# A change to a kernel

A Trainium2 kernel in raw Bass. Each change is traced through the code before it is run; then its result is given, and at the end why.

## The inputs

From the reference program:

~~~python
D_MODEL = 1024
BATCH = 1
SEQ = 256
DEPTH = 2
CTX_LEN = 256
GRID_W = 64
MLA_HEADS = 8
MLA_NOPE = 64
MLA_ROPE = 32
MLA_V = 64
MLA_QK = MLA_NOPE + MLA_ROPE
Q_LORA = 768
KV_LORA = 256
NA_HEADS = 8
NA_DIM = 64
NA_KH = 8
NA_KW = 16
D_FF = 4 * D_MODEL
N_BRANCH = 2
ROPE_BASE = 10000.0
ROPE_PAIRS = MLA_ROPE // 4
EPS = 1e-6
Q_BLOCK = 128
OFF_CQ = N_BRANCH * D_MODEL
OFF_CKV = OFF_CQ + Q_LORA
OFF_KR = OFF_CKV + KV_LORA
OFF_NA = OFF_KR + MLA_ROPE
IN_COLS = OFF_NA + 3 * NA_HEADS * NA_DIM
N_MEM = 256
GROUP_WIDTH = 512
D_MIX = 4 * GROUP_WIDTH
NORM_EPS = 1e-6
RET_HEADS = 4
RET_HEAD_DIM = 128
RET_CHUNK = 128
SSD_HEADS = 8
SSD_HEAD_DIM = 64
SSD_GROUPS = 2
SSD_STATE = 128
SSD_CONV = 4
SSD_CHUNK = 128
SSD_BC = SSD_GROUPS * SSD_STATE
SSD_CONV_DIM = GROUP_WIDTH + 2 * SSD_BC
SSD_NORM_GROUP = GROUP_WIDTH // SSD_GROUPS
DT_MIN = 1e-3
DT_MAX = 1e-1
A_INIT_MIN = 1.0
A_INIT_MAX = 16.0
SB_HEADS = 4
SB_HEAD_DIM = 128
SB_BLOCK = 128
MEM_HEADS = 4
MEM_HEAD_DIM = 128
def setup_inputs(seed=0):
    out = dict(first_inputs(seed))
    for name, value in second_inputs(seed + 1).items():
        if name != "x":
            out[name + "_2"] = value
    return out
def setup_inputs(seed=0):
    import zlib
    import numpy as np
    out = dict(_drawn_inputs(seed))
    spreads = {}
    factors = {'g_qa': 8.0,
     'g_mla_q': 8.0,
     'g_mla_k': 8.0,
     'g_na_q': 8.0,
     'g_na_k': 8.0,
     'rpb': 8.0,
     'pre_norm_g_2': 2.781,
     'post_norm_g_2': 4.782,
     'conv_b_2': 4.294,
     'd_skip_2': 200.0,
     'ssd_norm_g_2': 18.338,
     'mem_norm_g_2': 8.0}
    for name, (base, spread) in spreads.items():
        noise = np.random.default_rng([zlib.crc32(name.encode()), seed]).standard_normal(out[name].shape)
        drawn = base * np.exp(spread * noise) if base else spread * noise
        out[name] = jnp.asarray(drawn.astype(out[name].dtype))
    for name, factor in factors.items():
        out[name] = (out[name] * factor).astype(out[name].dtype)
    return out
~~~

## The kernel

This version passes the check below. Parts that the changes do not touch are left out, as marked.

~~~python
from contextlib import ExitStack
import numpy as np
import concourse.bass as bass
from concourse import mybir
F32 = mybir.dt.float32
ALU = mybir.AluOpType
ACT = mybir.ActivationFunctionType
AXX = mybir.AxisListType.X
P = 128
D, L, T, TC = 1024, 2, 256, 256
KT = D // P
TT = T + TC
QL, KVL, NH, NOPE, ROPE, VD = 768, 256, 8, 64, 32, 64
QK = NOPE + ROPE
ND = 64
FF = 4 * D
EPS = 1e-6
RING, SLOT = 5, 2048
BANKS = 8
W2 = 384
GRID, KW, KH = 64, 16, 8
# ... lines 22 to 27 stand in the diff
F32R = mybir.dt.float32r
RAW = 3
C_CQ, C_CKV, C_KR, C_NA = 2 * D, 2 * D + QL, 2 * D + QL + KVL, 2 * D + QL + KVL + ROPE
(O_RQ, O_RK, O_RV, O_RG, O_XBC, O_Z, O_DT, O_SQ, O_SK, O_SV, O_SG, O_MQ, O_MG, _) = np.cumsum(
# ... lines 32 to 41 stand in the diff
        for i in range(2):
            add(("ckv", l, i), "w_in", l, 0, KT, range(C_CKV + P * i, C_CKV + P * i + P))
        add(("kr", l), "w_in", l, 0, KT, range(C_KR, C_KR + ROPE))
        for which, c0 in (("nq", C_NA), ("nk", C_NA + 512)):
            for i in range(4):
# ... lines 47 to 55 stand in the diff
            add(("ada", l + 1, j), "w_ada", l + 1, 0, KT, range(256 * j, 256 * j + 256))
        for n in range(KT):
# ... lines 58 to 61 left out
            add(("g2", l, n), "w_in", l, 0, KT, range(D + P * n, D + P * n + P))
# ... lines 63 to 75 left out
        for which, c0, n in (("xbc", O_XBC, 8), ("rq", O_RQ, 4), ("rk", O_RK, 4), ("sq", O_SQ, 4),
                             ("sk", O_SK, 4), ("mq", O_MQ, 4)):
            for i in range(n):
                add((which, l, i), "w_in_2", l, 0, KT, range(c0 + P * i, c0 + P * i + P))
        for which, c0 in (("rv", O_RV), ("sv", O_SV)):
# ... lines 81 to 88 left out
def weight_chunks():
    chunks, place = [], {}
# ... lines 91 to 95 left out
        place[e[0]] = (len(chunks) - 1, chunks[-1][1], e[4], len(e[5]))
# ... lines 97 to 101 left out
    for i, (entries, _) in enumerate(chunks):
# ... lines 103 to 112 left out
def columns(sizes):
    at, out = 0, {}
# ... lines 115 to 118 left out
PARAMS, NPARAMS = columns([
# ... lines 120 to 127 left out
def program(nc, dram, numbers):
    chunks, place = weight_chunks()
    ctx = ExitStack()
    with ctx:
        def sb(name, shape):
            return ctx.enter_context(nc.sbuf_tensor(name, shape, F32))
        sems, count, seen, rings, turn, freed = {}, {}, {}, {}, {}, {}
        def sem(name):
            if name not in sems:
                sems[name] = ctx.enter_context(nc.semaphore(name))
                count[name] = 0
            return sems[name]
        def signal(name, *key, by=1):
            s = sem(name)
            count[name] += by
            assert (name, *key) not in seen, (name, *key)
            seen[(name, *key)] = count[name]
            return s, by
        def event(name, *key):
            assert not numbers or (name, *key) in numbers, (name, *key)
            return sem(name), numbers.get((name, *key), 1)
# ... lines 149 to 158 left out
        def chunk_used(i):
            return numbers.get(("chunk_used", i), ("none",))
# ... lines 161 to 166 left out
        ring = sb("ring", [P, RING, SLOT])
        h_at = ring_at + 4 * RING * SLOT
        h = sb("h", [P, KT, TT])
        wide_at = h_at + 4 * KT * TT
        wide = sb("wide", [P, 16384])
        assert nc.sbuf_base == wide_at + 4 * 16384
        x = sb("x", [P, KT, TT])
        sq_all = sb("sq", [P, 4, TT])
        rs_all = sb("rs", [P, 2, TT])
        tmp_all = sb("tmp", [P, 4, TT])
        par = sb("par", [P, NPARAMS])
        con = sb("con", [P, NCONST])
        mod_ctx = sb("mod_ctx", [P, L, 48])
        amp = sb("amp", [P, 2, KT, 2])
        silc = sb("silc", [P, 3, 16])
        gq = sb("gq", [P, 4])
        lowrank = sb("lowrank", [P, 4096])
        yT = sb("yT", [P, KT, TT])
# ... lines 185 to 190 stand in the diff
        h_parts = part("h_parts", [P, 2, KT, TT], wide_at)
        b_parts = part("b_parts", [P, 2, KT, TT], wide_at + 4 * 8192)
        slots = ring_slots(chunks)
# ... lines 194 to 198 left out
        def p(name, l=None):
            a, b = PARAMS[name]
            n = (b - a) // L if l is not None else b - a
            return par[:, a + (l or 0) * n:a + (l or 0) * n + n]
        def mod(l, s):
            return mod_ctx[:, l, :] if s else p("b_ada", l)
# ... lines 205 to 207 left out
        cq = lowrank[:, 0:3072].rearrange("p (k t) -> p k t", k=6)
        ckv = lowrank[:, 3072:4096].rearrange("p (k t) -> p k t", k=2)
        bias = lowrank[:, :].rearrange("p (q h k) -> p q h k", q=2, h=NH)
        yg = lowrank[:, :].rearrange("p (k t) -> p k t", k=KT)
        mq = wide[:, 0:4096].rearrange("p (h t) -> p h t", h=NH)
# ... lines 213 to 218 stand in the diff
        x2 = x[:, :, TC:TT]
        h2 = h[:, :, 0:T]
        memn = h[:, :, T:TT]
        mem = wide[:, 0:2048].rearrange("p (k t) -> p k t", k=KT)
        conv_in = wide[:, 2048:2048 + 8 * T].rearrange("p (i t) -> p i t", i=8)
        at = 2048 + 8 * T
        xbc = wide[:, at:at + 2048].rearrange("p (i t) -> p i t", i=8)
        at += 2048
        heads2, vals2 = {}, {}
        for name in ("rq", "rk", "sq", "sk", "mq", "memk"):
            heads2[name] = wide[:, at:at + 1024].rearrange("p (h t) -> p h t", h=4)
            at += 1024
        for name in ("rv", "sv", "memv", "xs"):
            vals2[name] = wide[:, at:at + 1024].rearrange("p (t e) -> p t e", t=2)
            at += 1024
        assert at <= 16384
# ... lines 235 to 266 left out
        block = ctx.enter_context(nc.Block())
        @block.tensor
        def _(pe):
# ... lines 270 to 272 left out
            def weights(*key):
                i, off, nk, w = place[key]
                if i != used["chunk"]:
                    used["chunk"] = i
                    pe.wait_ge(*event(f"weights_in{slots[i][1]}", i))
                used["open"].add(i)
                return ring[:, slots[i][1], off:off + nk * w].rearrange("p (k w) -> p k w", k=nk)
            def split_linear(ps, key, parts, t0, ready):
                i, off, nk, w = place[key]
# ... lines 282 to 285 left out
                w_hi, w_lo = (w_parts[slots[i][3]][:, a, off:off + nk * w].rearrange("p (k w) -> p k w", k=nk)
                              for a in range(2))
                for k in range(nk):
                    if ready:
                        pe.wait_ge(*event(*ready, k))
                    hi, lo = parts[:, 0, k, t0:TT], parts[:, 1, k, t0:TT]
                    pe.matmul(ps, w_hi[:, k, :], hi, start=k == 0, stop=False)
                    pe.matmul(ps, w_hi[:, k, :], lo, start=False, stop=False)
                    mm = pe.matmul(ps, w_lo[:, k, :], hi, start=False, stop=k == nk - 1)
                return mm
# ... lines 296 to 302 stand in the diff
                for k in range(nk):
                    if ready:
                        pe.wait_ge(*event(*ready, k))
                    mm = pe.matmul(out, w[:, k, :], src(k), start=first and k == 0, stop=last and k == nk - 1)
# ... lines 307 to 339 left out
            def softmax_attention(g, n, nk, score, value, until="y_copied", between=None):
                for u in range(n + 2):
# ... lines 342 to 346 left out
                    if u >= 2:
                        pe.wait_ge(*event("probs", g, u - 2))
                        ps = next_bank(g, "T", u - 2, until=("probT", g, u - 2))
                        for k in range(nk):
# ... lines 351 to 355 left out
            def one_value(g, hd, value, until):
                pe.wait_ge(*event("probT", g, 2 * hd + 1))
# ... lines 358 to 364 stand in the diff
                        mm = pe.matmul(ps[0:2, 0:256], silc[:, 2, 2 * k:2 * k + 2], w[:, k, :],
                                       start=k == 0, stop=k == KT - 1)
                    full(mm, "ada", l, j)
                if j:
                    ps = next_bank("adaT", l, j - 1, until=("mod", l, j - 1))
                    row = given("tmp", ("ada", l, j - 1))
                    pe.wait_ge(*event("ada_copied", l, j - 1))
                    for i in range(2):
                        mm = pe.transpose(ps[:, 2 * i:2 * i + 2], row[0:2, P * i:P * i + P], ident[0:2, 0:2])
                    full(mm, "adaT", l, j - 1)
            pe.wait_ge(*event("con_in"))
            for l in range(L):
                t0 = q0(l)
# ... lines 378 to 384 stand in the diff
                    for i in range(n):
                        ps = next_bank(name, l, i, until=("copied", name, l, i))
# ... lines 387 to 389 left out
                full(linear(ps[NOPE:QK, :], weights("kr", l), lambda k: h[:, k, :]), "kr", l, 0)
                sum_squares("cq", l, 6, cw)
                sum_squares("ckv", l, 2, TT)
                for name, c0 in (("nq", t0), ("nk", 0)):
# ... lines 394 to 409 left out
                        value_tile("nv", l, l, lambda k: h[:, k, :], i // 4, i % 4)
# ... lines 411 to 426 left out
                for gi, (gname, qs, ks, vs, rows, qcol, nk, _) in enumerate(groups(l)):
                    def score(ps, u):
# ... lines 429 to 433 left out
                        else:
                            pe.wait_ge(*event("normed", ("nk", 3), l, 0))
                        return pe.matmul(ps[:, 0:P * nk], qs[r, a, q:q + P], ks[r, a, 0:P * nk], start=True, stop=True)
                    def value(ps, hd):
                        for i, t in [(0, t) for t in range(4)] + ([(1, t) for t in range(4)] if gname[0] == "n" else []):
                            pe.wait_ge(*event("v_copied", "mv" if gname[0] == "m" else "nv", l, i, t))
# ... lines 440 to 448 left out
                for g in groups(l):
                    pe.wait_ge(*event("y_copied", (g[0], l), NH - 1))
# ... lines 451 to 474 left out
            for lw in range(L):
# ... lines 476 to 592 left out
                def mem_value(ps, hd):
                    for k in range(2):
                        pe.wait_ge(*event("v_copied", "memv", l, hd // 2, k))
                        mm = pe.matmul(ps[:, 0:T], vals2["memv"][:, k, P * hd:P * hd + P], probT[:, hd % 2, k, :],
# ... lines 597 to 606 left out
        @block.sync
        def _(sp):
            sp.dma_start(par[:, :], dram["par"]).then_inc(*signal("par_in", by=16))
            sp.dma_start(con[:, :], dram["con"]).then_inc(*signal("con_in", by=16))
            sp.dma_start(x[:, :, :], dram["x"]).then_inc(*signal("x_in", by=16))
# ... lines 612 to 625 stand in the diff
            sp.dma_start(dram["out"], x2).then_inc(*signal("result_stored", by=16))
            sp.wait_ge(*event("result_stored"))
        @block.gpsimd
        def _(pool):
            for l in range(L):
                pool.wait_ge(*event("psum_full", "mq", l, NH - 1))
                pool.dma_start(bias[:, :, :, :], dram["bias"][l]).then_inc(*signal("bias_in", l, by=16))
            pool.wait_ge(*event("psum_full", "out", L - 1, KT - 1))
            pool.dma_start(con2, dram["con2"]).then_inc(*signal("con2_in", by=16))
            pool.wait_ge(*event("psum_full", "ff2", L - 1, NG - 1, KT - 1))
            pool.dma_start(mem, dram["mem"]).then_inc(*signal("mem_in", by=16))
        @block.scalar
        def _(act):
            def rms(name, l, n, rows, w, used):
                r = take(act, "rs", (name, l), used)[0:rows, 0:w]
                act.wait_ge(*event("psum_full", "ss", name, l))
                act.activation(r, bank(("ss", name, l))[0:rows, 0:w], ACT.Ln, bias=eps[0:rows, :], scale=1.0 / n).then_inc(*signal("rs_log", name, l))
                act.wait_ge(*event("rs_log", name, l))
                act.activation(r, r, ACT.Exp, scale=-0.5).then_inc(*signal("rs", name, l))
            def square(name, l, k, n, src, rows=slice(0, P), kr=False):
# ... lines 646 to 650 left out
                act.activation(s[rows, 0:src.shape[-1]], src, ACT.Square).then_inc(*signal("squared", name, l, k))
# ... lines 652 to 654 left out
            def modulation(l, j):
                if j < ADA:
                    row = take(act, "tmp", ("ada", l, j), ("psum_full", "adaT", l, j))
                    act.wait_ge(*event("psum_full", "ada", l, j))
                    act.activation(row[0:2, 0:256], bank(("ada", l, j))[0:2, 0:256], ACT.Copy).then_inc(*signal("ada_copied", l, j))
            def softmax(g, n, w, between=None):
                for u in range(n + 2):
                    if u < n:
                        e = take(act, "prob", (g, u), ("psum_full", g, "T", u))
                        act.wait_ge(*event("neg_max", g, u))
                        act.activation(e[:, 0:w], bank((g, "S", u))[:, 0:w], ACT.Exp, bias=stat[:, u % 4, 0:1],
                                           accum_out=stat[:, u % 4, 1:2]).then_inc(*signal("exp", g, u))
                        if between:
                            between(u)
                    if u >= 2:
# ... lines 670 to 673 left out
                        act.activation(probT[:, (v // 2) % 2, 0:w // P, P * (v % 2):P * (v % 2) + P],
                                           bank((g, "T", v))[:, 0:w].rearrange("p (k q) -> p k q", q=P), ACT.Copy).then_inc(*signal("probT", g, v))
            split_next = {"at": 0}
            def split_weights(key, l):
                for i in range(split_next["at"], place[key][0] + 2):
                    split, slot, _, pair, before = slots[i]
                    split_next["at"] = i + 1
                    if not split:
                        continue
# ... lines 683 to 692 stand in the diff
                    act.activation(w_parts[pair][:, 0, 0:size], ring[:, slot, 0:size], ACT.Copy).then_inc(*signal("w_hi", i))
            act.preload_act_table_set("natural_log_exp_and_others")
            act.wait_ge(*event("par_in"))
            act.activation(silc[:, 0, :], p("c"), ACT.Exp, scale=-1.0).then_inc(*signal("c_exp"))
            act.wait_ge(*event("con_in"))
            act.wait_ge(*event("x_in"))
            for l in range(L):
                t0 = q0(l)
                cw = TT - t0
                def norm(name, c0, base):
# ... lines 703 to 706 left out
                    rms(name, l, D, P, TT - c0, ("scaled", name, l, KT - 1))
                    if name == "n2":
                        for k in range(KT):
# ... lines 710 to 713 left out
                            for s in ((1, 0) if c0 == 0 else (0,)):
                                cols = slice((1 - s) * TC, (1 - s) * TC + TC)
                                ins = act.activation(h_parts[:, 0, k, cols], r[:, cols], ACT.Identity,
                                                     bias=mod(l, s)[:, base + k:base + k + 1])
                            ins.then_inc(*signal("h_hi", name, l, k))
                        return
                    for k in range(KT):
                        act.wait_ge(*event("scaled", name, l, k))
                        for s in ((1, 0) if c0 == 0 else (0,)):
                            cols = slice((1 - s) * TC, (1 - s) * TC + TC)
                            ins = act.activation(h[:, k, cols], h[:, k, cols], ACT.Identity,
                                                 bias=mod(l, s)[:, base + k:base + k + 1])
                        ins.then_inc(*signal("h", name, l, k))
# ... lines 727 to 735 stand in the diff
                        square(name, l, i, n, heads1[name][:, i, c0:TT])
                act.wait_ge(*event("copied", "kr", l, 0))
                act.activation(krope[NOPE:QK, 1, :], krope[NOPE:QK, 0, :], ACT.Square).then_inc(*signal("kr_squared", l))
                rms("cq", l, QL, P, cw, ("normed", "cq", l, 5))
                rms("ckv", l, KVL, P, TT, ("normed", "ckv", l, 1))
                for name, c0 in (("nq", t0), ("nk", 0)):
# ... lines 742 to 747 left out
                for i in range(NH + 1):
                    if i < NH:
# ... lines 750 to 764 left out
                for gi, (gname, _, _, _, _, _, nk, _) in enumerate(groups(l)):
                    if gname == "na":
                        act.wait_ge(*event("psum_full", ("mla" if l else "mlac", l), "Y", NH - 1))
                        act.wait_ge(*event("psum_full", "nv", l, 1, 3))
# ... lines 769 to 776 left out
                for k in range(KT):
                    act.wait_ge(*event("y_copied", last, NH - 1))
                    act.activation(b_parts[:, 0, k, t0:TT], yT[:, k, t0:TT], ACT.Copy).then_inc(*signal("b_hi", "y", l, k))
                for n in range(KT):
                    split_weights(("g1", l, n), l)
                    for name, other in (("g1", "mo"), ("g2", "no")):
# ... lines 783 to 785 left out
                        act.activation(e[:, 0:cw], bank((name, l, n))[:, 0:cw], ACT.Exp, scale=-1.0).then_inc(*signal("gate_exp", name, l, n))
# ... lines 787 to 818 left out
            for lw in range(L):
# ... lines 820 to 829 left out
                act.activation(delta[:, 2, :], delta[:, 1, :], ACT.Exp).then_inc(*signal("dt_exp", l))
                act.wait_ge(*event("dt_exp", l))
                act.activation(delta[:, 3, :], delta[:, 2, :], ACT.Ln, bias=one).then_inc(*signal("dt_log", l))
                act.activation(delta[:, 5, 0:8], p("a_log", lw), ACT.Exp).then_inc(*signal("a_exp", l))
                for i in range(8):
                    e = take(act, "tmp", ("conv", l, i), ("xbc", l, i))
                    act.wait_ge(*event("conv", l, i))
                    act.activation(e[:, 0:T], xbc[:, i, :], ACT.Exp, scale=-1.0).then_inc(*signal("conv_exp", l, i))
                for name in ("sq", "sk", "mq"):
                    for i in range(4):
                        act.wait_ge(*event("psum_full", name, l, i))
                        act.activation(heads2[name][:, i, :], bank((name, l, i))[:, 0:T], ACT.Copy,
                                           scale=float(P) ** -0.5 if name == "mq" else 1.0).then_inc(*signal("copied2", name, l, i))
# ... lines 843 to 846 left out
                def gate_exp(n):
# ... lines 848 to 850 left out
                    act.activation(e[:, 0:T], bank(("gate", l, i))[:, 0:T], ACT.Exp, scale=-1.0).then_inc(*signal("gate_exp2", l, i))
                for t in range(2):
                    copy_values("xs", l, 0, t, vals2["xs"][:, t, :], ("xsT", l, t))
                for hd in range(8):
# ... lines 855 to 857 left out
                    act.activation(e[:, 0:W2], bank(("seg", l, hd))[:, 0:W2], ACT.Exp).then_inc(*signal("seg_exp", l, hd))
# ... lines 859 to 871 left out
                for hd in range(6):
                    if hd < 4:
# ... lines 874 to 876 left out
                        act.activation(s2[:, 0:W2], s2[:, 0:W2], ACT.Exp).then_inc(*signal("sb_exp", l, hd))
                        act.wait_ge(*event("sb_exp", l, hd))
                        act.activation(s[:, 0:W2], s2[:, 0:W2], ACT.Ln, bias=one).then_inc(*signal("sb_log", l, hd))
                        gate_exp(12 + hd)
                    if hd > 1:
                        z = given("work", ("sb_logit", l, hd - 2))[:, 0:W2]
                        act.wait_ge(*event("sb_tail", l, hd - 2))
                        act.activation(z, z, ACT.Exp).then_inc(*signal("sb_w", l, hd - 2))
# ... lines 885 to 890 left out
        def _(dve):
            steps = [0]
            def then(ins):
                steps[0] += 1
                ins.then_inc(*signal("vector_step", steps[0]))
                dve.wait_ge(*event("vector_step", steps[0]))
# ... lines 897 to 899 left out
            def add_square(name, l, k, w):
                s, before = (given("sq", (name, l, j))[:, 0:w] for j in (k, k - 1))
# ... lines 902 to 906 left out
                dve.tensor_tensor(s, s, before, ALU.add).then_inc(*signal("square_used", name, l, k - 1))
# ... lines 908 to 933 left out
            def split_weights(key):
                for i in range(split_next["at"], place[key][0] + 2):
                    split, slot, _, pair, _ = slots[i]
                    split_next["at"] = i + 1
# ... lines 938 to 941 left out
                    dve.tensor_tensor(w_parts[pair][:, 1, 0:size], ring[:, slot, 0:size],
                                      w_parts[pair][:, 0, 0:size].bitcast(F32), ALU.subtract).then_inc(*signal("w_lo", i))
            def low_part(parts, k, src, cols, name, *key):
                dve.wait_ge(*event(f"{name}_hi", *key, k))
                dve.tensor_tensor(parts[:, 1, k, cols], src, parts[:, 0, k, cols].bitcast(F32),
                                  ALU.subtract).then_inc(*signal(f"{name}_lo", *key, k))
            dve.wait_ge(*event("par_in"))
            dve.wait_ge(*event("c_exp"))
            then(dve.tensor_scalar(silc[:, 1, :], silc[:, 0, :], 1.0, None, ALU.add))
            then(dve.reciprocal(silc[:, 0, :], silc[:, 1, :]))
# ... lines 952 to 957 stand in the diff
                    return
                a = bank(("adaT", l, j))[:, 0:4].rearrange("p (n s) -> p n s", s=2)
                dve.wait_ge(*event("psum_full", "adaT", l, j))
                for s in (1, 0):
                    ins = dve.tensor_tensor(mod(l, s)[:, 2 * j:2 * j + 2], a[:, :, s], p("b_ada", l)[:, 2 * j:2 * j + 2],
                                            ALU.add)
                ins.then_inc(*signal("mod", l, j))
            for l in range(L):
                t0 = q0(l)
                cw = TT - t0
                def norm(name, c0, which):
                    dve.wait_ge(*event("rs", name, l))
                    r = given("rs", (name, l))
                    for k in range(KT):
                        for s in ((1, 0) if c0 == 0 else (0,)):
                            cols = slice((1 - s) * TC, (1 - s) * TC + TC)
                            ins = dve.scalar_tensor_tensor(h[:, k, cols], x[:, k, cols], amp[:, which, k, s:s + 1],
                                                           r[:, cols.start - c0:cols.stop - c0], ALU.mult, ALU.mult)
                        ins.then_inc(*signal("scaled", name, l, k))
# ... lines 977 to 1001 stand in the diff
                for name, c0 in (("nq", t0), ("nk", 0)):
                    gain = gq[:, 2 + l:3 + l] if name == "nq" else p("g_na_k", l)
                    for i in range(5):
                        if i < 4:
                            copy(name, l, i, heads1[name][:, i, c0:TT])
                        if i:
# ... lines 1008 to 1013 stand in the diff
                dve.wait_ge(*event("kr_squared", l))
                dve.tensor_tensor(e, bank(("krot", l))[NOPE:QK, 0:T], c("sin")[NOPE:QK, :], ALU.mult).then_inc(*signal("krot_sin", l))
                then(dve.tensor_tensor(kr, kr, c("cos")[NOPE:QK, :], ALU.mult))
                dve.wait_ge(*event("krot_sin", l))
                then(dve.tensor_tensor(kr, kr, e, ALU.add))
                for i in range(NH + 1):
                    if i < NH:
                        r = slice(NOPE * (i % 2), NOPE * (i % 2) + NOPE)
                        dve.wait_ge(*event("psum_full", "mk", l, i // 2))
                        dve.tensor_copy(mk[0:NOPE, i, :], bank(("mk", l, i // 2))[r, :]).then_inc(*signal("copied", "mk", l, i))
                    if i:
                        v = i - 1
                        dve.wait_ge(*event("rs", ("mk", v), l))
                        r = given("rs", (("mk", v), l))
# ... lines 1028 to 1035 stand in the diff
                        scale_norm(("mq", v), l, 0, mq[0:QK, v, t0:TT], gq[0:QK, l:l + 1], slice(0, QK), cw, (("mq", v), l))
                    if i > 1:
                        v = i - 2
                        e = krope[NOPE:QK, 0, T * (v % 2):T * (v % 2) + T]
                        q = mq[NOPE:QK, v, TC:TT]
                        dve.wait_ge(*event("psum_full", "qrot", l, v))
                        dve.tensor_tensor(e, bank(("qrot", l, v))[NOPE:QK, 0:T], c("sin")[NOPE:QK, :], ALU.mult).then_inc(*signal("q_sin", l, v))
# ... lines 1043 to 1048 stand in the diff
                        dve.wait_ge(*event("psum_full", (gname, l), "Y", hd))
                        dve.tensor_copy(yT[r, y0 + hd // 2, qcol:qcol + T], bank(((gname, l), "Y", hd))[r, 0:T]).then_inc(*signal("y_copied", (gname, l), hd))
                    if gname == "na":
# ... lines 1052 to 1057 left out
                    softmax((gname, l), 2 * NH, P * nk, gname == "na", y_out, next_modulation)
                split_weights(("g1", l, 0))
                for k in range(KT):
                    dve.wait_ge(*event("b_hi", "y", l, k))
                    ins = dve.tensor_tensor(b_parts[:, 1, k, t0:TT], yT[:, k, t0:TT],
                                            b_parts[:, 0, k, t0:TT].bitcast(F32), ALU.subtract)
                    ins.then_inc(*(signal("b_lo", "y", l, k) if k < 4 else signal("b_lo", "y4", l, k - 4)))
# ... lines 1065 to 1078 left out
                def residual(n, base, done, *key):
                    dve.wait_ge(*event("psum_full", *key))
                    for s in ((1, 0) if t0 == 0 else (0,)):
                        cols = slice((1 - s) * TC, (1 - s) * TC + TC)
                        ins = dve.scalar_tensor_tensor(
                            x[:, n, cols], bank(key)[:, cols.start - t0:cols.stop - t0],
                            mod(l, s)[:, base + n:base + n + 1], x[:, n, cols], ALU.mult, ALU.add)
                    ins.then_inc(*signal(done, *key[1:]))
# ... lines 1087 to 1092 left out
                for k in range(KT + 1):
                    if k < KT:
                        r = take(dve, "raw", ("n2", l, k), ("h_lo", "n2", l, k))
                        for s in ((1, 0) if t0 == 0 else (0,)):
                            cols = slice((1 - s) * TC, (1 - s) * TC + TC)
                            ins = dve.scalar_tensor_tensor(
                                r[:, cols], x[:, k, cols], amp[:, 1, k, s:s + 1],
                                given("rs", ("n2", l))[:, cols.start - t0:cols.stop - t0], ALU.mult, ALU.mult)
                        ins.then_inc(*signal("scaled", "n2", l, k))
                    if k:
# ... lines 1103 to 1105 left out
                        for s in ((1, 0) if t0 == 0 else (0,)):
                            cols = slice((1 - s) * TC, (1 - s) * TC + TC)
                            ins = dve.scalar_tensor_tensor(h_parts[:, 1, v, cols], r[:, cols], mod(l, s)[:, 24 + v:25 + v],
                                                           h_parts[:, 0, v, cols].bitcast(F32), ALU.add, ALU.subtract)
                        ins.then_inc(*signal("h_lo", "n2", l, v))
# ... lines 1111 to 1132 left out
                    dve.tensor_scalar(memn[:, k, :], mem[:, k, :], p("mem", l - L)[:, k:k + 1], None,
                                      ALU.mult).then_inc(*signal("memn", l, k))
# ... lines 1135 to 1137 left out
            dve.wait_ge(*event("rs", "mem", 2))
# ... lines 1139 to 1144 left out
            for lw in range(L):
# ... lines 1146 to 1159 left out
                for i in range(9):
                    if i < 8:
# ... lines 1162 to 1167 left out
                        for j in range(1, 4):
                            ins = dve.scalar_tensor_tensor(xbc[:, i, j:T], conv_in[:, i, 0:T - j], taps[:, 3 - j:4 - j],
                                                           xbc[:, i, j:T], ALU.mult, ALU.add)
                            then(ins) if j < 3 else ins.then_inc(*signal("conv", l, i))
# ... lines 1172 to 1293 left out
                for k in range(KT):
                    then(dve.scalar_tensor_tensor(yo[:, k, :], yo[:, k, :], p("post", lw)[:, k:k + 1],
# ... lines 1296 to 1299 left out
    return seen
def lay_out(a):
    def cols(v):
        v = np.asarray(v, np.float32)
        return v.reshape(-1, P).T
# ... lines 1305 to 1307 left out
        return out
    def feature_major(v):
# ... lines 1310 to 1319 stand in the diff
    params = {
        "c": cvec.reshape(2, KT, P).transpose(2, 1, 0).reshape(P, -1),
        "b_ada": cols(a["b_ada"]), "g_attn": cols(a["g_attn"]), "g_mlp": cols(a["g_mlp"]),
        "g_qa": cols(a["g_qa"]), "g_kva": cols(a["g_kva"]), "g_mla_q": pad(a["g_mla_q"]),
        "g_mla_k": pad(a["g_mla_k"]), "g_na_q": two(a["g_na_q"]), "g_na_k": two(a["g_na_k"]),
        "pre": cols(a["pre_norm_g_2"]), "post": cols(a["post_norm_g_2"]), "mem": cols(a["mem_norm_g_2"]),
        "ssd": cols(a["ssd_norm_g_2"]),
        "conv_w": a["conv_w_2"].reshape(L, 4, 8, P).transpose(3, 0, 2, 1).reshape(P, -1),
        "conv_b": cols(a["conv_b_2"]), "d_skip": cols(np.repeat(a["d_skip_2"], 64, axis=1)),
        "dt_bias": np.broadcast_to(a["dt_bias_2"].reshape(1, -1), (P, 16)),
        "a_log": np.broadcast_to(a["a_log_2"].reshape(1, -1), (P, 16))}
    par = np.zeros((P, NPARAMS), np.float32)
    for name, v in params.items():
        par[:, PARAMS[name][0]:PARAMS[name][1]] = v
# ... lines 1334 to 1339 left out
    inside = (kr >= r_start) & (kr < r_start + kh) & (kc >= c_start) & (kc < c_start + KW)
    dr = np.clip(kr - qr + KH - 1, 0, 2 * KH - 2)
# ... lines 1342 to 1348 stand in the diff
    con = np.zeros((P, NCONST), np.float32)
    put = lambda arr, table, name, v, r=slice(0, P): arr.__setitem__((r, slice(*table[name])), v)
# ... lines 1351 to 1358 left out
    put(con, CONST, "rot", rot, slice(NOPE, QK))
# ... lines 1360 to 1363 left out
    row = (t // GRID).astype(np.float32)[None, :] * inv[:, None]
# ... lines 1365 to 1377 left out
    put(con2, CONST2, "decay", np.concatenate([
        causal_pair(lambda s, l: np.where(s <= l, np.exp((l - s) * g), 0.0) * P ** -0.5) for g in log_g], axis=1))
    inv = (10000.0 ** (-np.arange(0, P, 2, dtype=np.float32) / P)).astype(np.float32)
    ang = t.astype(np.float32)[None, :] * inv[:, None]
    put(con2, CONST2, "cos", np.concatenate([np.cos(ang), np.cos(ang)]))
    put(con2, CONST2, "sin", np.concatenate([np.sin(ang), -np.sin(ang)]))
    return {"con": con, "con2": con2}
def kernel(**inputs):
    import concourse.bacc as bacc
# ... lines 1387 to 1393 stand in the diff
    _, numbers = build({})
    nc, again = build(numbers)
# ... lines 1396 to 1398 left out
    return np.ascontiguousarray(out.transpose(2, 1, 0).reshape(1, T, D))
~~~

## The check

Each version is built for the chip and then run in the instruction-level simulator with its race detector on. The run must end, and the outputs must be finite and agree with the reference within bounds. A version can fail by a data race, a semaphore race, a deadlock, NaN or inf, wrong values, a read of memory that it has not written, or a refusal by the build. The simulator fills memory that was never written with NaN and refuses most reads of bytes that still belong to an earlier tile.

## Change 1, to the kernel above

~~~diff
--- before.py
+++ after.py
@@ -22,6 +22,9 @@
 NEG = -1e30
 GATES = [4, 5, 6, 7, 0, 1, 2, 3] + list(range(8, 16))
 ADA = 24
+FIRST = 8
+AFTER = {("cq", 1): 1, ("cq", 3): 1, ("cq", 5): 1, ("ckv", 1): 1, ("nq", 0): 1, ("nq", 2): 2, ("nk", 0): 1,
+         ("nk", 2): 2, ("uk", 3): 1, ("nv", 0): 1, ("uq", 0): 1, ("uq", 3): 2, ("uq", 6): 1}
 GT = 8
 NG = FF // P // GT
 SPLIT = ("g1", "mo", "no", "g2", "out", "ff1", "ff2")
@@ -32,10 +35,16 @@
     [0, 512, 512, 512, 512, 1024, 512, 8, 512, 512, 512, 512, 512, 512]).tolist()
 def weight_entries():
     out = []
+    late = [FIRST]
     def add(key, src, l, k0, nk, cols):
         out.append((key, src, l, k0, nk, cols))
+        if l == 0 and src != "w_ada":
+            for _ in range(AFTER.get((key[0], *key[2:]), 0)):
+                j = late[0]
+                late[0] += 1
+                add(("row", 0, j), "w_ada", 0, 0, KT, range(256 * j, 256 * j + 256))
     for l in range(L):
-        for j in range(ADA if l == 0 else 0):
+        for j in range(FIRST if l == 0 else 0):
             add(("ada", l, j), "w_ada", l, 0, KT, range(256 * j, 256 * j + 256))
         for i in range(6):
             add(("cq", l, i), "w_in", l, 0, KT, range(C_CQ + P * i, C_CQ + P * i + P))
@@ -47,9 +56,9 @@
                 add((which, l, i), "w_in", l, 0, KT, range(c0 + P * i, c0 + P * i + P))
         for i in range(NH // 2):
             add(("uk", l, i), "w_ukv", l, 0, 2, [P * h + e for h in (2 * i, 2 * i + 1) for e in range(NOPE)])
-        add(("uv", l), "w_ukv", l, 0, 2, [P * h + NOPE + e for h in range(NH) for e in range(VD)])
         for i in range(2):
             add(("nv", l, i), "w_in", l, 0, KT, range(C_NA + 1024 + 256 * i, C_NA + 1280 + 256 * i))
+        add(("uv", l), "w_ukv", l, 0, 2, [P * h + NOPE + e for h in range(NH) for e in range(VD)])
         for h in range(NH):
             add(("uq", l, h), "w_uq", l, 0, 6, range(QK * h, QK * h + QK))
         for j in range(ADA if l + 1 < L else 0):
@@ -185,6 +194,8 @@
         prob_all = sb("prob", [P, 3, TT])
         probT = sb("probT", [P, 2, 4, T])
         stat = sb("stat", [P, 4, 4])
+        c_rows = sb("c_rows", [P, 2, D])
+        mod_sum = sb("mod_sum", [P, 2, 48])
         def part(name, shape, at):
             return nc.alloc_sbuf_tensor_at(name, shape, F32R, offset=at)
         w_parts = [part("w_parts0", [P, 2, SLOT], ring_at + 4 * RAW * SLOT), part("w_parts1", [P, 2, SLOT], h_at)]
@@ -213,6 +224,8 @@
         mk = wide[:, 4096:8192].rearrange("p (h t) -> p h t", h=NH)
         nq = wide[:, 8192:10240].rearrange("p (h t) -> p h t", h=4)
         nk = wide[:, 10240:12288].rearrange("p (h t) -> p h t", h=4)
+        product = probT[:, :, :, :].rearrange("p a k t -> p a (k t)")
+        c_sig = wide[:, 0:2 * D].rearrange("p (s k) -> p s k", s=2)
         mv = wide[:, 12288:14336].rearrange("p (t e) -> p t e", t=4)
         nv = wide[:, 14336:16384].rearrange("p (t e) -> p t e", t=4)
         heads1 = {"mq": mq, "mk": mk, "nq": nq, "nk": nk, "cq": cq, "ckv": ckv}
@@ -296,7 +309,7 @@
             def full(ins, *key):
                 ins.then_inc(*signal("psum_full", *key))
                 for i in used["open"]:
-                    seen[("chunk_used", i)] = key
+                    seen[("chunk_used", i)] = ("psum_full", *key)
                 used["open"] = set()
             def linear(out, w, src, ready=None, first=True, last=True):
                 nk = w.shape[1]
@@ -358,7 +371,7 @@
                 ps = next_bank(g, "Y", hd, until=(until, g, hd))
                 full(value(ps, hd), g, "Y", hd)
             def modulation(l, j):
-                if j < ADA:
+                if j < (ADA if l else FIRST):
                     w = weights("ada", l, j)
                     ps = next_bank("ada", l, j, until=("ada_copied", l, j))
                     for k in range(KT):
@@ -378,7 +391,7 @@
                 cw = TT - t0
                 if l == 0:
                     pe.wait_ge(*event("silu_c"))
-                    for j in range(ADA + 1):
+                    for j in range(FIRST + 1):
                         modulation(0, j)
                 sum_squares("n1", l, KT, TT)
                 for name, n, c0 in (("cq", 6, t0), ("ckv", 2, 0)):
@@ -612,14 +625,16 @@
             at = 0
             for i, (_, size) in enumerate(chunks):
                 split, slot, before, _, _ = slots[i]
+                if i == FIRST + 2:
+                    sp.dma_start(c_rows[:, :, :], dram["c_rows"]).then_inc(*signal("rows_in", by=16))
                 if before is not None and slots[before][0]:
                     sp.wait_ge(*event("w_lo", before))
                 elif before is not None:
-                    sp.wait_ge(*event("psum_full", *chunk_used(before)))
+                    sp.wait_ge(*event(*chunk_used(before)))
                 if not split and i and slot >= RAW:
                     ended = [j for j in range(i) if slots[j][0]]
                     if ended:
-                        sp.wait_ge(*event("psum_full", *chunk_used(ended[-1])))
+                        sp.wait_ge(*event(*chunk_used(ended[-1])))
                 sp.dma_start(ring[:, slot, 0:size], dram["w"][at:at + P * size].rearrange("(p s) -> p s", p=P)).then_inc(*signal(f"weights_in{slot}", i, by=16))
                 at += P * size
             sp.wait_ge(*event("x_out", 2 * L - 1, KT - 1))
@@ -683,10 +698,10 @@
                     size = chunks[i][1]
                     act.wait_ge(*event(f"weights_in{slot}", i))
                     if before is not None:
-                        act.wait_ge(*event("psum_full", *chunk_used(before)))
+                        act.wait_ge(*event(*chunk_used(before)))
                     elif pair == 0:
                         for s in range(RAW, RING):
-                            act.wait_ge(*event("psum_full", *chunk_used(max(
+                            act.wait_ge(*event(*chunk_used(max(
                                 j for j in range(i) if not slots[j][0] and slots[j][1] == s))))
                     else:
                         act.wait_ge(*event("h_lo", "h", l, KT - 1))
@@ -727,9 +742,16 @@
                 if l == 0:
                     for k in range(KT):
                         square("n1", 0, k, KT, x[:, k, :])
-                    for j in range(ADA):
+                    for j in range(FIRST):
                         modulation(0, j)
                 norm("n1", 0, 0)
+                if l == 0:
+                    act.wait_ge(*event("rows_in"))
+                    act.activation(c_sig, c_rows[:, :, :], ACT.Exp, scale=-1.0).then_inc(*signal("rows_exp"))
+                    act.wait_ge(*event("rows_one"))
+                    act.activation(c_sig, c_sig, ACT.Ln).then_inc(*signal("rows_log"))
+                    act.wait_ge(*event("rows_log"))
+                    act.activation(c_sig, c_sig, ACT.Exp, scale=-1.0).then_inc(*signal("rows_sig"))
                 for name, n, c0 in (("cq", 6, t0), ("ckv", 2, 0)):
                     for i in range(n):
                         act.wait_ge(*event("copied", name, l, i))
@@ -952,6 +974,21 @@
             dve.tensor_tensor(silc[:, 2, :], silc[:, 0, :], p("c"), ALU.mult).then_inc(*signal("silu_c"))
             for i, (name, n) in enumerate((("g_mla_q", QK), ("g_na_q", ND))):
                 then(dve.tensor_scalar(gq[:, 2 * i:2 * i + 2], p(name), float(n) ** -0.5, None, ALU.mult))
+            row_next = {"at": 2 * FIRST}
+            def row_block():
+                b = row_next["at"]
+                row_next["at"] = b + 1
+                i = place["row", 0, b // 2][0]
+                w = ring[:, slots[i][1], D * (b % 2):D * (b % 2) + D]
+                if b % 2 == 0:
+                    dve.wait_ge(*event(f"weights_in{slots[i][1]}", i))
+                if b > 2 * FIRST:
+                    dve.wait_ge(*event("row_used", b - 1))
+                for s in range(2):
+                    ins = dve.scalar_tensor_tensor(product[:, s, :], w, 1.0, c_rows[:, s, :], ALU.mult, ALU.mult,
+                                                   accum_out=mod_sum[:, s, b:b + 1])
+                ins.then_inc(*signal("row_used", b))
+                seen[("chunk_used", i)] = ("row_used", b)
             def modulation(l, j):
                 j -= 1
                 if j < 0:
@@ -977,25 +1014,38 @@
                 if l == 0:
                     for k in range(1, KT - 1):
                         add_square("n1", 0, k, TT)
-                    for j in range(ADA + 1):
+                    for j in range(FIRST + 1):
                         modulation(0, j)
-                dve.wait_ge(*event("mod", l, ADA - 1))
-                for which, g in ((0, "g_attn"), (1, "g_mlp")):
+                dve.wait_ge(*event("mod", l, (ADA if l else FIRST) - 1))
+                def gains(which, g):
                     for s in range(2):
                         at = 8 + 24 * which
                         then(dve.scalar_tensor_tensor(amp[:, which, :, s], mod(l, s)[:, at:at + 8], 1.0, p(g, l),
                                                       ALU.add, ALU.mult))
+                gains(0, "g_attn")
+                if l:
+                    gains(1, "g_mlp")
                 norm("n1", 0, 0)
+                if l == 0:
+                    dve.wait_ge(*event("rows_exp"))
+                    dve.tensor_scalar(c_sig, c_sig, 1.0, 1e19, ALU.add, ALU.min).then_inc(*signal("rows_one"))
+                    dve.wait_ge(*event("rows_sig"))
+                    then(dve.tensor_tensor(c_rows[:, :, :], c_rows[:, :, :], c_sig, ALU.mult))
+                def row_blocks(n):
+                    for _ in range(n if l == 0 else 0):
+                        row_block()
                 for name, n, c0 in (("cq", 6, t0), ("ckv", 2, 0)):
                     for i in range(n):
                         copy(name, l, i, heads1[name][:, i, c0:TT])
                         if name == "cq" and i > 1:
                             add_square("cq", l, i - 1, cw)
+                        row_blocks(1)
                 dve.wait_ge(*event("psum_full", "kr", l, 0))
                 dve.tensor_copy(krope[NOPE:QK, 0, :], bank(("kr", l, 0))[NOPE:QK, :]).then_inc(*signal("copied", "kr", l, 0))
                 dve.wait_ge(*event("copied", "kr", l, 0))
                 dve.tensor_scalar(krope[NOPE:QK, 2, :], krope[NOPE:QK, 0, :], p("g_mla_k", l)[NOPE:QK, :], None,
                                       ALU.mult).then_inc(*signal("kr_gain", l))
+                row_blocks(1)
                 for name, n, c0, g in (("cq", 6, t0, "g_qa"), ("ckv", 2, 0, "g_kva")):
                     for i in range(n):
                         scale_norm(name, l, i, heads1[name][:, i, c0:TT], p(g, l)[:, i:i + 1], slice(0, P), TT - c0, (name, l))
@@ -1008,6 +1058,7 @@
                             dve.wait_ge(*event("squared", (name, i - 1), l, 0))
                             scale_norm((name, i - 1), l, 0, heads1[name][:, i - 1, c0:TT], gain, slice(0, P), TT - c0,
                                        ((name, i - 1), l))
+                        row_blocks(1)
                 kr = krope[NOPE:QK, 2, TC:TT]
                 e = krope[NOPE:QK, 0, 0:T]
                 dve.wait_ge(*event("psum_full", "krot", l))
@@ -1028,8 +1079,11 @@
                         dve.scalar_tensor_tensor(mk[0:NOPE, v, :], mk[0:NOPE, v, :], p("g_mla_k", l)[0:NOPE, :],
                                                  r[0:NOPE, :], ALU.mult, ALU.mult)
                         dve.tensor_tensor(mk[NOPE:QK, v, :], krope[NOPE:QK, 2, :], r[NOPE:QK, :], ALU.mult).then_inc(*signal("k_ready", l, v))
+                    if i % 2 == 0:
+                        row_blocks(1)
                 for i in range(NH + 2):
                     if i < NH:
+                        row_blocks(1)
                         copy("mq", l, i, mq[0:QK, i, t0:TT], slice(0, QK))
                     if 0 < i <= NH:
                         v = i - 1
@@ -1043,6 +1097,14 @@
                         then(dve.tensor_tensor(q, q, c("cos")[NOPE:QK, :], ALU.mult))
                         dve.wait_ge(*event("q_sin", l, v))
                         dve.tensor_tensor(q, q, e, ALU.add).then_inc(*signal("roped", "mq", l, v))
+                if l == 0:
+                    dve.wait_ge(*event("row_used", 47))
+                    dve.tensor_tensor(mod(l, 1)[:, 2 * FIRST:48], mod_sum[:, 1, 2 * FIRST:48], p("b_ada", l)[:, 2 * FIRST:48],
+                                      ALU.add).then_inc(*signal("late_mod", 1))
+                    dve.wait_ge(*event("late_mod", 1))
+                    then(dve.tensor_tensor(mod(l, 0)[:, 2 * FIRST:48], mod_sum[:, 0, 2 * FIRST:48], mod(l, 0)[:, 2 * FIRST:48],
+                                           ALU.add))
+                    gains(1, "g_mlp")
                 for gi, (gname, _, _, _, _, qcol, nk, y0) in enumerate(groups(l)):
                     def y_out(hd):
                         r = slice(VD * (hd % 2), VD * (hd % 2) + VD)
@@ -1310,10 +1372,13 @@
         return np.ascontiguousarray(v.T.reshape(KT, P, -1).transpose(1, 0, 2))
     chunks, _ = weight_chunks()
     parts = []
+    def block(key, src, l, k0, nk, cc):
+        v = a[src][l, k0:k0 + P * nk][:, list(cc)]
+        if key[0] == "row":
+            return v.T.reshape(len(cc) // P, P, P * nk).transpose(1, 0, 2).reshape(P, -1)
+        return v.reshape(nk, P, len(cc)).transpose(1, 0, 2).reshape(P, -1)
     for entries, size in chunks:
-        parts.append(np.concatenate([
-            a[src][l, k0:k0 + P * nk][:, list(cc)].reshape(nk, P, len(cc)).transpose(1, 0, 2).reshape(P, -1)
-            for _, src, l, k0, nk, cc in entries], axis=1).ravel())
+        parts.append(np.concatenate([block(*e) for e in entries], axis=1).ravel())
     w = np.concatenate(parts)
     cvec = np.stack([a["c"][0], a["c_ctx"]])
     two = lambda v: np.concatenate([v, v], axis=1).T
@@ -1342,7 +1407,7 @@
     dc = np.clip(kc - qc + KW - 1, 0, 2 * KW - 2)
     bias = np.where(inside, a["rpb"][:, :, dr, dc], np.float32(NEG))
     bias = np.ascontiguousarray(bias.reshape(L, NH, 2, P, T).transpose(0, 3, 2, 1, 4)).astype(np.float32)
-    return {"w": w, "par": par, "bias": bias, "mem": feature_major(a["mem_2"][0]),
+    return {"w": w, "par": par, "c_rows": np.ascontiguousarray(np.broadcast_to(cvec[None], (P, 2, D))), "bias": bias, "mem": feature_major(a["mem_2"][0]),
             "x": feature_major(np.concatenate([a["ctx"][0], a["x"][0]])), **constants()}
 def constants():
     i = np.arange(P)
@@ -1387,7 +1452,7 @@
     from concourse.bass_utils import run_bass_kernel_spmd
     arrays = lay_out({k: np.asarray(v) for k, v in inputs.items()})
     def build(numbers):
-        nc = bacc.Bacc("TRN2", target_bir_lowering=False, num_devices=1)
+        nc = bacc.Bacc("TRN2", target_bir_lowering=False, num_devices=1, dynamic_dma_scratch_size=1024)
         dram = {n: nc.dram_tensor(f"in_{n}", v.shape, F32, kind="ExternalInput").ap() for n, v in arrays.items()}
         dram["out"] = nc.dram_tensor("out_0", (P, KT, T), F32, kind="ExternalOutput").ap()
         return nc, program(nc, dram, numbers)
~~~

### Trace

1. Hunks in order.
- `FIRST`, `AFTER`: layer 0 keeps 8 PE modulation chunks; 16 `("row", 0, j)` chunks are threaded into the weight order.
- `weight_entries`: `add` emits the rows; `uv` moves behind `nv`.
- Buffers: `c_rows` [P,2,1024], `mod_sum` [P,2,48]; views `product` over `probT` and `c_sig` over `wide[:, 0:2048]`.
- PE: `chunk_used` stores a full event name; layer 0 modulation stops at FIRST.
- SP: `c_rows` load before chunk 10; waits use `event(*chunk_used(...))`.
- ACT: the same waits, plus the Exp/Ln/Exp sigmoid chain (`rows_in`, `rows_exp`, `rows_one`, `rows_log`, `rows_sig`).
- DVE: `row_block`, `gains`, block calls, `late_mod`.
- Host: transposed row packing, `c_rows` array, DMA scratch 1024.

2. Counts. `AFTER` sums: cq 3, ckv 1, nq 3, nk 3, uk 1, nv 1, uq 4, total 16, so j runs 8..23. Block calls: 8 in cq/ckv, 1 after kr, 5+5 in nq/nk, 5 at even i of 0..8, 8 in mq, total 32, so b runs 16..47. `row_used` 47 exists. The recursive `add` has src `w_ada` and stops there.

3. Chunk layout for layer 0. A row entry is 8*256 = 2048 = SLOT, so it has a chunk to itself and starts at 0, as `D * (b % 2)` assumes. Summing printed entry widths against SLOT: 8 cq01, 9 row8, 10 cq23, 11 row9, 12 cq45, 13 row10, 14 ckv, 15 row11, 16 kr+nq0, 17 row12, 18 nq12, 19–20 rows 13–14, 21 nq3+nk0, 22 row15, 23 nk12, 24–25 rows 16–17, 26 nk3+uk, 27 row18, 28 nv0, 29 row19, 30 nv1, 31 uv+uq0, 32 row20, 33 uq1–3, 34–35 rows 21–22, 36 uq4–6, 37 row23. The packing and slot functions are left out; five slots in rotation are taken for these unsplit chunks.

4. Can the DVE wait for a chunk whose slot only a later DVE block frees? First trip: block 16 follows copy cq0 and needs chunk 9, in the slot of chunk 4, an `ada` chunk long used. Block 18 needs 11 (behind 6). Block 20 needs 13, behind 8, whose cq1 is copied; 14 is behind row8, finished by block 17. Middle: copy nq1 needs 18, behind row10, finished by block 21; block 28 needs 20, behind row11, finished at 23. Copy nk3 needs 26 behind 21, with 25 behind row14, finished at 29. Late: block 38 needs 29, behind row16 (blocks 32, 33). Block 40 needs 32, behind row18 (37); chunk 31 is behind 26, whose last `uk` result the DVE has already copied. No cycle on these trips.

5. The remaining trips depend on PE using `nv` before `uq`: chunk 33 (uq1) sits behind nv0, chunk 35 behind nv1. The PE lines around `value_tile("nv", ...)` are left out except that call, which stands ahead of the group loop. Moving `uv` behind `nv` fits a PE order of nv, then uv and uq. If `uv` came between `uk` tiles, chunk 31 would wait on 26; no printed line shows this. This stays a residual risk, not a finding.

6. Is a slot overwritten under a reader? `ins.then_inc(*signal("row_used", b))` is attached to the second multiply and `seen[("chunk_used", i)]` ends as the odd block. SP waits that event before the next load. The first multiply precedes it in the strict DVE FIFO. The even block waits `weights_in`; its odd sibling reads the same landed chunk. The next increment on that slot's semaphore follows use, hence follows the earlier wait.

7. Event naming. In the first build `chunk_used` gives `("none",)`, and `event` accepts anything while `numbers` is empty. The second build finds every printed unsplit user: PE entries begin with `psum_full`, rows with `row_used`. All four printed `chunk_used` waits dropped their hard prefix, consistently.

8. Sigmoid. SP issues `c_rows` at i=10, after chunks that need only `ada` work. ACT waits `rows_in`, writes exp(-c); DVE waits `rows_exp`, adds 1 and caps; ACT waits `rows_one`, Ln, waits `rows_log`, Exp; DVE waits `rows_sig` and multiplies, with `then` closing its write. Both engines reach this after `norm("n1")`, so neither holds the other. Exp and Ln share the preloaded set. `c_sig` occupies the first half of `mq`, whose printed first writer is the later DVE copy.

9. Operands of the row multiply: w and `c_rows` both start at partition 0, so the quadrant hang that the Trainium skill describes for two SBUF inputs cannot arise. `product` is [P,2,1024], exactly 2*4*256. Block b waits `row_used` b-1, ordering the reuse of `product`. Is `probT` written early by ACT? `softmax` waits `neg_max`, produced by DVE after the `row_used` 47 wait. The accumulator column is assumed to be the sum of products; the Trainium skill does not name the reduction for this instruction.

10. Values. `v.T.reshape(2, P, 1024)` puts output column 256j+128i+p at partition p, block 2j+i, matching `mod` column 2j+i. `cvec` order is c, then c_ctx, matching s=0 and s=1. FIRST=8 yields columns 0..15: shift and scale of n1. Columns 16..47 serve `residual`, `gains(1, ...)` at 32..39 and n2, all after the late add. `mod(l, 1)` reads the bias before `mod(l, 0)` overwrites it in place, with `late_mod` waited between. Columns 0..15 of `mod_sum` are unwritten and unread.

11. Loop bounds and rings: PE and DVE run `FIRST + 1`, ACT runs FIRST; `mod` 7 is signalled. Layer 1 still uses ADA. Dropping 16 iterations shifts `tmp` by 16 (ring of 4) and banks by 32 (8 banks), leaving the phase unchanged.

12. Space: c_rows 8192 B plus mod_sum 384 B are 8576 B per partition. If the previous scratch was the 16 KiB carveout, 15360 B are released. The full total cannot be formed because PARAMS and CONST are left out. The smaller scratch serves only four Pool DMAs, with long contiguous runs per partition. No printed line sets a minimum.

13. Weighing: no fault follows from the printed lines. The riskiest access is the DVE read of ring slots that SP refills; `sp.wait_ge(*event(*chunk_used(before)))` with the `row_used` entry closes it. Hidden PE order (deadlock) and the shrunken scratch (refusal) remain. A pass is forecast.

Verdict before the run: it passes the check (chance of passing: 77 in 100).

### Result

The version passed the check. It also gave the right result on a Trainium2 chip.

## Why change 1 passed

A near version failed with a data race:

~~~text
RaceCondition: Single-core race (core 0)
WRITE(product) without proper synchronization with prior op WRITE(product) which is DVE instruction #49, but this WRITE is only synchronized with DVE instructions through #47.
Prior Instruction I-14257 : DVE TensorScalarPtr wait:S[weights_in4]>=32 out=[dt.float32@product_set:[[1024, 128], [1, 1024]], dt.float32@mod_sum_set+16:[[96, 128], [1, 1]]] in=[dt.float32@ring_set+8192:[[10240, 128], [1, 1024]], 1, dt.float32@c_rows_set:[[2048, 128], [1, 1024]]] op0=AluOpType.mult reverse0=False op1=AluOpType.mult reverse1=False apply_transpose=False is_tensor_scalar_addr=False is_scalar_tensor_tensor=True is_tensor_tensor_scan=False negate_second_output=False 
[cut]
~~~

From that version to this one:

~~~diff
--- before.py
+++ after.py
@@ -196,5 +196,4 @@
         stat = sb("stat", [P, 4, 4])
         c_rows = sb("c_rows", [P, 2, D])
-        product = sb("product", [P, D])
         mod_sum = sb("mod_sum", [P, 2, 48])
         def part(name, shape, at):
@@ -226,4 +225,5 @@
         nq = wide[:, 8192:10240].rearrange("p (h t) -> p h t", h=4)
         nk = wide[:, 10240:12288].rearrange("p (h t) -> p h t", h=4)
+        product = probT[:, :, :, :].rearrange("p a k t -> p a (k t)")
         c_sig = wide[:, 0:2 * D].rearrange("p (s k) -> p s k", s=2)
         mv = wide[:, 12288:14336].rearrange("p (t e) -> p t e", t=4)
@@ -983,6 +983,8 @@
                 if b % 2 == 0:
                     dve.wait_ge(*event(f"weights_in{slots[i][1]}", i))
+                if b > 2 * FIRST:
+                    dve.wait_ge(*event("row_used", b - 1))
                 for s in range(2):
-                    ins = dve.scalar_tensor_tensor(product[:, :], w, 1.0, c_rows[:, s, :], ALU.mult, ALU.mult,
+                    ins = dve.scalar_tensor_tensor(product[:, s, :], w, 1.0, c_rows[:, s, :], ALU.mult, ALU.mult,
                                                    accum_out=mod_sum[:, s, b:b + 1])
                 ins.then_inc(*signal("row_used", b))
~~~

The easiest place to break is the discarded elementwise output of `row_block`. Each block issues two `scalar_tensor_tensor` instructions. Only `accum_out` is kept; no printed line reads `product` as a result.

Two lines keep it ordered. `product[:, s, :]` gives the two writes of a block disjoint halves. `dve.wait_ge(*event("row_used", b - 1))` stands before the next block reuses them. The increment sits on the s=1 multiply, and the message counts synchronization as "DVE instructions through #47", so that wait also covers the s=0 write before it. Block 16 needs no such wait: no printed instruction writes `probT` earlier.

The near version wrote `product[:, :]` both times with no wait. The prior write, I-14257, has `mod_sum_set+16` (s=0, b=16) and `ring_set+8192` (slot 4, first half). The second writer is cut off; likely it is the s=1 multiply of block 16, directly behind. Either new line alone would leave a pair: s=0 against s=1, or block 17 against block 16 (not run).

The rule comes from the message: on the DVE, same-engine order does not order two writes. The Trainium skill measures only a stale same-engine read after a write on DVE, not this case. Since nothing reads those bytes, harm on a chip is unlikely (near version not run there).

Later use of `probT` by `softmax` follows `neg_max`, which the DVE produces after waiting for `row_used` 47.

The trace in hindsight. The forecast was right. Step 9 decided it: "Block b waits `row_used` b-1, ordering the reuse of `product`". It gives the shape [P,2,1024] but never states that s=0 and s=1 of one block write different halves, which is the pair the near version most likely failed on. Step 13 ranked the ring refill as riskiest instead.

Recounted: 16 rows, 32 blocks, chunks 8 to 37, 8576 bytes added.

Steps 3, 5, 11 and 12 rested on left-out packing, slot, PE-order, ring or size lines. The pass settles the open doubts of steps 5 and 12: no deadlock from the `uv` order and no refusal over the 1024 scratch. The chip result separately supports the row sums of steps 9 and 10.

To carry over. When a loop of vector instructions with `accum_out` dumps its elementwise output into scratch, check write against write both inside one trip and between trips, even if nothing reads the scratch; this checker accepts a wait or an explicit drain between them, or disjoint bytes.
